# A change to a kernel

A Trainium2 kernel in raw Bass. Each change is traced through the code before it is run; then its result is given, and at the end why.

## The inputs

From the reference program:

~~~python
D_MODEL = 1024
BATCH = 1
SEQ = 256
DEPTH = 2
M_HEADS = 4
M_HEAD_DIM = 256
M_WIDTH = M_HEADS * M_HEAD_DIM
M_CHUNK = 128
CONV_WIDTH = 5
ATT_SLOTS = 8
ATT_HEAD_DIM = 64
ATT_PATTERNS = ((128, 1), (512, 4), (2048, 16))
N_PATTERNS = 3
ATT_HEADS = ATT_SLOTS * N_PATTERNS
ATT_WIDTH = ATT_HEADS * ATT_HEAD_DIM
ATT_OUT = ATT_SLOTS * ATT_HEAD_DIM
D_FF = -(-8 * D_MODEL // (3 * 256)) * 256
DN_ALPHA = (2 * DEPTH) ** 0.25
DN_BETA = (8 * DEPTH) ** -0.25
LN_EPS = 1e-5
NEG = -1e30
IN_SECTIONS = (2 * M_WIDTH, M_WIDTH, M_WIDTH, 4 * M_HEADS, 3 * ATT_WIDTH, 2 * D_MODEL)
N_IN = sum(IN_SECTIONS)
CTX_LEN = 256
GRID_W = 64
N_MIXERS = 4
MLP_HIDDEN = 4 * D_MODEL
N_MOD = 6
NORM_EPS = 1e-6
NEG_INF = -1e30
ATTN_HEADS = 16
ATTN_KV_HEADS = 4
ATTN_GROUP = ATTN_HEADS // ATTN_KV_HEADS
HEAD_DIM = D_MODEL // ATTN_HEADS
WINDOW = 128
ATTN_BLOCK = 128
ROPE_BASE = 10000.0
ROPE_AXIS_DIM = HEAD_DIM // 2
ROPE_FREQS = ROPE_AXIS_DIM // 2
GLA_HEADS = 4
GLA_VAL_DIM = D_MODEL
def setup_inputs(seed=0):
    out = dict(first_inputs(seed))
    for name, value in second_inputs(seed + 1).items():
        if name != "x":
            out[name + "_2"] = value
    return out
def setup_inputs(seed=0):
    import zlib
    import numpy as np
    out = dict(_drawn_inputs(seed))
    spreads = {}
    factors = {'conv_w': 5.326,
     'conv_b': 58.199,
     'gn_w': 8.0,
     'b_ada': 5.21,
     'g_pre_mix_2': 4.575,
     'g_post_mix_2': 6.206,
     'g_pre_mlp_2': 6.005,
     'g_post_mlp_2': 6.824,
     'attn_sink_2': 8.0,
     'gla_gate_bias_2': 3.632,
     'gla_g_norm_2': 40.021}
    for name, (base, spread) in spreads.items():
        noise = np.random.default_rng([zlib.crc32(name.encode()), seed]).standard_normal(out[name].shape)
        drawn = base * np.exp(spread * noise) if base else spread * noise
        out[name] = jnp.asarray(drawn.astype(out[name].dtype))
    for name, factor in factors.items():
        out[name] = (out[name] * factor).astype(out[name].dtype)
    return out
~~~

## The kernel

This version passes the check below. Parts that the changes do not touch are left out, as marked.

~~~python
import concourse.bass as bass
import concourse.mybir as mybir
import numpy as np
from contextlib import ExitStack
F32 = mybir.dt.float32
ALU = mybir.AluOpType
ACT = mybir.ActivationFunctionType
AX = mybir.AxisListType
P = 128
D = 1024
KD = D // P
T = 256
NT = T // P
DEPTH = 2
# ... lines 15 to 40 left out
HP = 256
CK = D + 4
# ... lines 43 to 45 left out
START_ORDER = [0, 4, 1, 5, 2, 6, 3, 7]
# ... lines 47 to 49 left out
ADA_NEXT = list(range(8))
# ... lines 51 to 80 left out
def second_constants():
# ... lines 82 to 84 left out
    first = (i % 32) < 16
# ... lines 86 to 105 left out
def first_constants():
# ... lines 107 to 117 left out
    for tt in range(NT):
        rows = tc[tt * P:tt * P + P]
        for g, (win, dil) in enumerate(PATTERNS):
            cols = np.arange(T) if g == 0 else rows
            d = np.abs(rows[:, None] - cols[None, :])
            seen = (d <= dil * (win // (2 * dil))) & (d % dil == 0)
            first = (0, T, T + P)[g]
            dist[:, tt, first:first + len(cols)] = np.where(seen, -d * float(SLOPES[g, 0] / SLOPES[0, 0]), NEG)
# ... lines 126 to 129 left out
    at, out = 0, {}
# ... lines 131 to 136 left out
M, ARENA = memory([("RING", RING * KH * PW), ("ADAW", ADA_SLOTS * 2 * CK), ("CROW", 3 * CK),
                   ("SMALL", SMALL2), ("CST", max(NCST, 2 * P + 3 * KH * T)),
                   ("ADAC", 6 * KD), ("ADACX", 6 * KD), ("COLS", 3 * KD), ("GROW", 2 * D),
                   ("H", NT * D), ("PAR", NPAR),
                   ("STAT", 32), ("GATE", 288), ("UT", KD * T), ("QK", 16 * T), ("SIG", KD * T), ("AQ", 12 * T),
                   ("AK", 12 * T), ("VM", NT * M_WIDTH), ("VA", NT * A_WIDTH), ("WORK", 12 * T)])
M2, ARENA2 = memory([("X", 4 * D), ("SM2", 384), ("UT2", KD * 2 * T), ("GT2", 32 * 2 * T + 320)])
M2 = {k: v + M["H"] for k, v in M2.items()}
ARENA = max(ARENA, ARENA2 + M["H"])
# ... lines 146 to 148 left out
class Progress:
    phase = ""
    def __init__(self, engine, marks):
        self.engine, self.marks, self.count, self.phase_now = engine, marks, 0, ""
    def step(self, name=None):
        self.count += 1
        if name is not None:
            self.marks[Progress.phase, self.engine, name] = self.count
        return 1
    def drained(self, key):
        if key is None:
            return self.step()
        self.marks[Progress.phase, "drainer", key] = self.engine
        return self.step(key + " drained")
    def at(self, name):
        return self.marks.get((Progress.phase, self.engine, name), 1)
    def start(self, phase):
        self.over()
        Progress.phase, self.count, self.phase_now = phase, 0, phase
# ... lines 168 to 172 left out
def program(nc, a, out, marks):
    with ExitStack() as ctx:
        def sem(name):
            return ctx.enter_context(nc.semaphore(name))
        arena = ctx.enter_context(nc.sbuf_tensor("arena", [P, ARENA], F32))
        banks = [ctx.enter_context(nc.psum_tensor(f"bank{i}", [P, 512], F32)) for i in range(8)]
        pe_of, act_of, dve_of = ({s: sem(f"{e}_done {s}") for s in STAGES} for e in ("pe", "act", "dve"))
        rows1_in, rows2_in = sem("rows1_in"), sem("rows2_in")
# ... lines 181 to 187 stand in the diff
        masks_in, first_free = sem("masks_in"), sem("first_free")
        params_in, prev_in, ranks_in = sem("params_in"), sem("prev_in"), sem("ranks_in")
        small_in, par2_in = sem("small_in"), sem("par2_in")
        PE, AC, DV = (Progress(n, marks) for n in ("pe", "act", "dve"))
        def area(start, *shape):
            n = int(np.prod(shape))
            v = arena[:, start:start + n]
            if len(shape) == 1:
# ... lines 196 to 209 left out
        colA, colB, colT = (area(M["COLS"] + KD * i, KD) for i in range(3))
        grow = area(M["GROW"], 2, D)
        H = area(M["H"], NT, D)
# ... lines 213 to 222 left out
        UT = area(M["UT"], KD, T)
# ... lines 224 to 269 left out
        X = area(M2["X"], 4, D)
# ... lines 271 to 315 left out
        def start_panel(q):
            n = START_ORDER.index(q)
            if n == 0:
                return area(M["CROW"] + CK, 2, CK)
            return area(M["QK"] + (n - 1) * 2 * CK if n < 6 else M["VA"] + (n - 6) * 2 * CK, 2, CK)
# ... lines 321 to 324 left out
        def half_source(job, q):
            return a["w_ada"][job, q * HP:q * HP + HP, :].rearrange("(c p) k -> p c k", p=P)
# ... lines 327 to 340 left out
        def tile(key):
            return banks[marks.get((Progress.phase, "bank", key), 0)]
        block = ctx.enter_context(nc.Block())
        @block.tensor
        def _(pe):
# ... lines 346 to 382 left out
            def drained(key, stage=None):
                stage = stage or Progress.phase
                who = marks.get((stage, "drainer", key))
                if who == "act":
                    pe.wait_ge(act_of[stage], AC.of(stage, key + " drained"))
                if who == "dve":
                    pe.wait_ge(dve_of[stage], DV.of(stage, key + " drained"))
# ... lines 390 to 414 left out
            def half_tiles(keys, ws, n, tt, tiles):
                for key, w in zip(keys, ws):
# ... lines 417 to 419 left out
                    for j in range(2):
                        for i in range(KD):
                            if i % 4 == 0 and j == 0:
                                drained(f"U {tt} {i // 4}")
                            mm(ps[:, j * T + tt * P:j * T + tt * P + P], w[i][:, (2 * n + j) * P:(2 * n + j + 1) * P],
                               UT[:, i, tt * P:tt * P + P], start=(i == 0), stop=(i == KD - 1),
                               done=key if tt and j == 1 and i == KD - 1 else None)
            def gate_row(key, cols, stage=None):
                for half in range(2):
                    ps = open_tile(f"{key} {half}")
                    pe.wait_ge(dve_of[stage or Progress.phase], DV.of(stage or Progress.phase, "next " + key if stage else key))
                    for j in range(4):
                        col = cols[:, 4 * half + j:4 * half + j + 1]
                        mm(ps[:, j * P:j * P + P], col.to_broadcast([P, P]), ident, done=f"{key} {half}" if j == 3 else None)
            def pe_mini(h, s):
# ... lines 435 to 444 left out
                elif s == 1:
# ... lines 446 to 450 left out
                elif s == 2:
# ... lines 452 to 466 left out
            pe.sem_inc(panels_free, RING)
            pe.wait_ge(cst_in, 16)
            for l in range(DEPTH):
# ... lines 470 to 474 left out
                    tile_transposes("T", 0)
                o_keys, v_keys = [f"O {i}" for i in range(4)], [f"VM {i}" for i in range(4)]
                tiles, wides = {}, {}
                def values_of(k, n):
# ... lines 479 to 482 left out
                    mm(tiles[v_keys[n]][:, :], UT[:, k, tt * P:tt * P + P], wides[k][:, PW * (n // 2):PW * (n // 2) + PW],
# ... lines 484 to 494 left out
                    pe.wait_ge(dve_of[f"layer {l - 1}"], DV.of(f"layer {l - 1}", "ln2 1"))
                    tile_transposes("T", 1)
                for k in range(KD):
                    if k not in wides:
                        wides[k] = wide()
                    if l and k % 4 == 0:
# ... lines 501 to 509 stand in the diff
                        for j in range(2):
                            c = M_WIDTH + (2 * n + j) * P
                            mm(tiles[o_keys[n]][:, j * T:j * T + T], wides[k][:, c:c + P], UT[:, k, :],
                               start=(k == 0 and j == 0), stop=(k == KD - 1 and j == 1),
                               done=o_keys[n] if j and k == KD - 1 else None)
                    for n in range(4):
# ... lines 516 to 521 left out
                for tt in range(NT):
                    for i in range(KD):
                        mm(ps[:, tt * 16:tt * 16 + 16], UT[:, i, tt * P:tt * P + P], w_gate[:, i, :],
                           start=(i == 0), stop=(i == KD - 1), done="G" if tt == 1 and i == KD - 1 else None)
                for p in range(4):
                    w = panel()
                    for n in range(2):
                        feature_tiles(f"QK {2 * p + n}", w, n, UT)
# ... lines 530 to 541 left out
                for p in range(6):
                    w = panel()
                    for n in range(2):
                        feature_tiles(f"AQK {2 * p + n}", w, n, UT)
# ... lines 546 to 548 left out
                def va(j, w):
                    g, tt = j // 2, j % 2
                    ps = open_tile(f"VA {j}")
                    for i in range(KD):
                        x = UT[:, i, tt * P:tt * P + P]
                        if g:
                            x = by_residue(UT[:, i, :])[:, tt, :]
                        mm(ps[:, :PW], x, w[i][:, :PW], start=(i == 0), stop=(i == KD - 1),
                           done=f"VA {j}" if i == KD - 1 else None)
                def scores(u):
# ... lines 559 to 561 left out
                    for tt in range(NT):
                        keys = [f"SC {2 * u + e} {tt}" for e in range(2)]
                        tiles = [open_tile(k) for k in keys]
                        for g, (c0, c1, k0) in enumerate(((0, T, 0), (T, T + P, tt * P), (T + P, T + 2 * P, tt * P))):
                            for e in range(2):
                                rows = slice(A_DIM * e, A_DIM * e + A_DIM)
# ... lines 568 to 1076 left out
        def _(act):
            def func(out, x, f, **kw):
                return nc.scalar.activation(out, x, f, **kw)
            def drain(key, out, f=ACT.Copy):
                return nc.scalar.activation(out, tile(key)[:, :out.free_size()], f)
            def modulated(tag, i):
                act.wait_ge(pe_done, PE.at(f"{tag} {i} full"))
                ps = tile(f"{tag} {i}")
                for j in range(2):
                    ft = 2 * i + j
                    func(UT[:, ft, :], ps[:, j * T:j * T + T], ACT.Identity, scale=colA[:, ft:ft + 1],
                        bias=colB[:, ft:ft + 1]).then_inc(
                        act_done, AC.drained(f"{tag} {i}" if j else None))
# ... lines 1090 to 1094 left out
            def context_root(tt):
# ... lines 1096 to 1099 left out
                func(roots[:, 1, 2 + tt:3 + tt], xsq[:, 2 + tt:3 + tt], ACT.Sqrt, scale=1.0 / D, bias=RMS_EPS).then_inc(
                    act_done, AC.step(f"C x root {tt}"))
            def context_modulated(j):
                act.wait_ge(pe_done, PE.at(f"C {j} full"))
                ps = tile(f"C {j}")
                for e in range(2):
                    ft = 2 * j + e
                    func(UT2[:, ft, T:], ps[:, e * T:e * T + T], ACT.Identity, scale=colX[:, 1, ft:ft + 1],
                        bias=adacx[:, 0, ft:ft + 1]).then_inc(act_done, AC.drained(f"C {j}" if e else None))
            def root_of(name, tt):
                act.wait_ge(dve_done, DV.at(f"{name} moments {tt}"))
                func(rstd[:, tt:tt + 1], mv[:, tt, 1:2], ACT.Sqrt, bias=LN_EPS).then_inc(act_done, AC.step(f"{name} root {tt}"))
            def tile_modulated(tag, tt, hs):
                for h in hs:
                    act.wait_ge(pe_done, PE.at(f"{tag} {tt} {h} full"))
                    ps = tile(f"{tag} {tt} {h}")
                    for e in range(4):
                        ft = 4 * h + e
                        func(UT[:, ft, tt * P:tt * P + P], ps[:, e * P:e * P + P], ACT.Identity, scale=colA[:, ft:ft + 1],
                            bias=colB[:, ft:ft + 1]).then_inc(act_done, AC.drained(f"{tag} {tt} {h}" if e == 3 else None))
            def root(name):
                act.wait_ge(dve_done, DV.at(name + " moments"))
                func(rstd[:, :], mv[:, :, 1], ACT.Sqrt, bias=LN_EPS).then_inc(act_done, AC.step(name + " root"))
            def act_mini(h, s):
                if s == 0:
                    act.wait_ge(dve_done, DV.at(f"negmax {h}"))
                    for j in range(4):
                        func(Am[:, j // 2, j % 2, :], Am[:, j // 2, j % 2, :], ACT.Exp, bias=small[:, 1, j:j + 1]).then_inc(
                            act_done, AC.step())
                    func(small[:, 3, :], small[:, 2, :], ACT.Exp, scale=-1.0).then_inc(act_done, AC.step(f"exp {h}"))
                elif s == 1:
# ... lines 1131 to 1135 left out
                elif s == 2:
                    root(f"head {h}")
            def layer_params(l):
                act.dma_start(area(par, NPAR), a["params"][l]).then_inc(params_in, 16)
                if l:
                    act.dma_start(rows[:, :, :].rearrange("p a b -> p (a b)"),
                                  a["ln_prev"][l].partition_broadcast(P)).then_inc(prev_in, 16)
            layer_params(0)
            for l in range(DEPTH):
                AC.start(f"layer {l}")
# ... lines 1146 to 1160 stand in the diff
                    act.wait_ge(dve_of[f"layer {l - 1}"], DV.of(f"layer {l - 1}", "ln2 1"))
                    tile_modulated("T", 1, (0,))
                for nj in range(8):
                    if nj < 4:
                        act.wait_ge(pe_done, PE.at(f"O {nj} full"))
                        drain(f"O {nj}", SIG[:, 2 * nj:2 * nj + 2, :].rearrange("p a b -> p (a b)"), ACT.Sigmoid).then_inc(
# ... lines 1167 to 1179 left out
                func(gw[:, 1, :], gw[:, 0, :], ACT.Exp, scale=-1.0).then_inc(act_done, AC.step())
                act.wait_ge(act_done, AC.count)
                func(gw[:, 2, :], gw[:, 1, :], ACT.Ln, bias=1.0).then_inc(act_done, AC.step("softplus"))
# ... lines 1183 to 1207 left out
                def exponentials_of(u):
                    for n in (2 * u, 2 * u + 1):
                        act.wait_ge(dve_done, DV.at(f"slot negmax {n}"))
                        for tt in range(NT):
                            func(SC[n % 2][:, tt, :], SC[n % 2][:, tt, :], ACT.Exp, scale=A_DIM ** -0.5,
                                bias=att[:, n % 2, 1, tt:tt + 1], accum_out=att[:, n % 2, 2, tt:tt + 1]).then_inc(
# ... lines 1214 to 1261 left out
                act.wait_ge(dve_done, DV.at("cols U"))
# ... lines 1263 to 1295 left out
            def x_root(tag, at, tt):
# ... lines 1297 to 1300 left out
                func(roots[:, 1, tt:tt + 1], xsq[:, tt:tt + 1], ACT.Sqrt, scale=1.0 / D, bias=RMS_EPS).then_inc(
                    act_done, AC.step(f"{tag} x root {tt}"))
            def fast_half(tag, at, nh):
# ... lines 1304 to 1311 left out
                func(aux1[:, :2 * nh // P], ssq[:, 0, :2 * nh // P], ACT.Identity, scale=1.0 / D, bias=RMS_EPS).then_inc(
                    act_done, AC.step(f"{tag} first half"))
            def fast_roots(tag, at, nh, n, after):
# ... lines 1315 to 1323 left out
                for tt in tts:
                    func(roots[:, 0, tt:tt + 1], ssq[:, 1, tt:tt + 1], ACT.Sqrt, scale=1.0 / D, bias=aux1[:, tt:tt + 1]).then_inc(
# ... lines 1326 to 1330 left out
            def norm_roots(tag, at, tiles_, after, evict=None):
# ... lines 1332 to 1334 left out
                func(aux1[:, :tiles_], ssq[:, 0, :tiles_], ACT.Identity, scale=1.0 / D, bias=RMS_EPS).then_inc(
                    act_done, AC.step(f"{tag} first half"))
                for tt in range(tiles_):
                    squares(tag, at, tt, 1)
                    act.wait_ge(act_done, AC.count)
                    func(roots[:, 0, tt:tt + 1], ssq[:, 1, tt:tt + 1], ACT.Sqrt, scale=1.0 / D, bias=aux1[:, tt:tt + 1]).then_inc(
# ... lines 1341 to 1348 left out
            def modulated2(tag, tt, sec):
                act.wait_ge(pe_done, PE.at(f"{tag} {tt} 0 full"))
                ps = tile(f"{tag} {tt} 0")
                for ft in range(4):
                    func(UT2[:, ft, tt * P:tt * P + P], ps[:, ft * P:ft * P + P], ACT.Identity,
                        scale=colX[:, tt // 2, ft:ft + 1], bias=(adacx if tt >= 2 else adac)[:, sec, ft:ft + 1]).then_inc(
# ... lines 1355 to 1393 left out
            for tt in range(NT):
                act.wait_ge(dve_of[last], DV.of(last, f"x {tt}"))
                act.wait_ge(act_done, AC.count)
                func(csq, H[:, tt, :], ACT.Square, accum_out=xsq[:, tt:tt + 1]).then_inc(act_done, AC.step(f"X x squares {tt}"))
                act.wait_ge(act_done, AC.count)
                func(roots[:, 1, tt:tt + 1], xsq[:, tt:tt + 1], ACT.Sqrt, scale=1.0 / D, bias=RMS_EPS).then_inc(
                    act_done, AC.step(f"X x root {tt}"))
            for tt, h in ((0, 0), (0, 1), (1, 0)):
                act.wait_ge(pe_done, PE.at(f"X {tt} {h} full"))
                ps = tile(f"X {tt} {h}")
                for e in range(4):
                    ft = 4 * h + e
                    func(UT2[:, ft, tt * P:tt * P + P], ps[:, e * P:e * P + P], ACT.Identity, scale=colX[:, 0, ft:ft + 1],
                        bias=adac[:, 0, ft:ft + 1]).then_inc(act_done, AC.drained(f"X {tt} {h}" if e == 3 else None))
# ... lines 1408 to 1422 left out
            def latent_exps(t, e):
# ... lines 1424 to 1430 left out
                func(st_[:, 3, :], st_[:, 1, :], ACT.Exp, bias=sinks[:, n:n + 1]).then_inc(act_done, AC.step(f"hexp {t} {e}"))
            def context_exps(t, e):
# ... lines 1433 to 1437 left out
                for tt in range(2):
                    func(con[:, tt, :], ps[:, tt * T:tt * T + T], ACT.Exp, scale=HD ** -0.5,
                        bias=st_[:, 1, 2 + tt:3 + tt], accum_out=st_[:, 2, 2 + tt:3 + tt]).then_inc(
# ... lines 1441 to 1488 left out
            def biased(h):
                if h:
                    act.wait_ge(dve_done, DV.at(f"gsum {h - 1}"))
                for d in range(2):
                    act.wait_ge(pe_done, PE.at(f"Z {h} {d} full"))
                    ps = tile(f"Z {h} {d}")
                    func(gZ[:, d, :], ps[:, :], ACT.Identity, bias=g_bias[:, d, h:h + 1]).then_inc(
                        act_done, AC.drained(f"Z {h} {d}"))
            def decays(h):
                lo = gL[:, h % 2, :, :].rearrange("p a b -> p (a b)")
                act.wait_ge(dve_done, DV.at(f"gabs {h}"))
                func(lo, lo, ACT.Exp, scale=-1.0).then_inc(act_done, AC.step())
                act.wait_ge(act_done, AC.count)
                func(lo, lo, ACT.Ln, bias=1.0).then_inc(act_done, AC.step(f"gln {h}"))
            def exponentials(h):
                act.wait_ge(dve_done, DV.at(f"gargs {h}"))
                b = gL[:, h % 2, :, :]
                func(gKI[:, 0, :], b[:, 0, :T], ACT.Exp, scale=-1.0 / G_TAU).then_inc(act_done, AC.step())
                func(gKI[:, 1, :], gQD[:, 1, :], ACT.Exp, scale=-1.0 / G_TAU).then_inc(act_done, AC.step())
                func(gQD[:, 0, :], b[:, 0, :T], ACT.Exp, scale=1.0 / G_TAU).then_inc(act_done, AC.step())
                func(gKE[:, 0, :], gKE[:, 0, :], ACT.Exp, scale=-1.0 / G_TAU).then_inc(act_done, AC.step())
                func(gKE[:, 1, :], b[:, 1, :], ACT.Exp, scale=1.0 / G_TAU).then_inc(act_done, AC.step())
                act.wait_ge(act_done, AC.count)
                func(gQD[:, 1, :], gQD[:, 1, :], ACT.Exp, scale=1.0 / G_TAU).then_inc(act_done, AC.step())
                func(gdec[:, :, 0:4], gends[:, h % 2, :, :], ACT.Exp, scale=1.0 / G_TAU).then_inc(act_done, AC.step(f"gexp {h}"))
# ... lines 1514 to 1533 left out
            def gq(h):
                act.wait_ge(pe_done, PE.at(f"GQ {h} full"))
                ps = tile(f"GQ {h}")
                func(gQT[:, h, :], ps[:, :T], ACT.Copy, scale=G_DK ** -0.5).then_inc(act_done, AC.drained(f"GQ {h}"))
# ... lines 1538 to 1540 left out
            for h in range(G_HEADS):
# ... lines 1542 to 1564 left out
                func(gst[:, 2:4], gst[:, 0:2], ACT.Sqrt, scale=1.0 / G_DV, bias=RMS_EPS).then_inc(act_done, AC.step(f"groot {h}"))
# ... lines 1566 to 1582 left out
        def _(dve):
            V = nc.vector
            st = {"ada": 0}
            def tt_(out, x, y, op):
                return V.tensor_tensor(out, x, y, op)
            def ts(out, x, s1, s2, op0, op1=None):
                return V.tensor_scalar(out, x, s1, s2, op0, op1) if op1 is not None else V.tensor_scalar(out, x, s1, None, op0)
            def stt(out, x, s, y, op0, op1, **kw):
                return V.scalar_tensor_tensor(out=out, in0=x, scalar=s, in1=y, op0=op0, op1=op1, **kw)
            def ada(q, n, conds, cols=(0, 1)):
                if cols[0] == 0:
                    dve.wait_ge(ada_in[n % ADA_SLOTS], 16 * (n // ADA_SLOTS + 1))
                products(adaw[:, n % ADA_SLOTS], q, conds, cols)
                if cols[-1] == 1:
                    dve.wait_ge(dve_done, DV.count)
                    dve.sem_inc(ada_free, 1)
            def products(w, q, conds, cols=(0, 1)):
                for c in cols:
                    for i, (tag, at) in enumerate(conds):
                        last = i == len(conds) - 1
                        dst = (adacx if tag.endswith("x") else adac)[:, q // 4, 2 * (q % 4) + c:2 * (q % 4) + c + 1]
                        if not last:
                            dve.wait_ge(dve_done, DV.count)
                        elif i:
                            dve.wait_ge(dve_done, DV.count)
# ... lines 1608 to 1614 stand in the diff
                ts(colT[:, c], adac[:, sec + 1, c], 1.0, None, ALU.add).then_inc(dve_done, DV.step())
                dve.wait_ge(dve_done, DV.count)
                tt_(colA[:, c], colT[:, c], g, ALU.mult).then_inc(dve_done, DV.step())
                tt_(colB[:, c], colT[:, c], b, ALU.mult).then_inc(dve_done, DV.step())
                dve.wait_ge(dve_done, DV.count)
                tt_(colB[:, c], colB[:, c], adac[:, sec, c], ALU.add).then_inc(
                    dve_done, DV.step(f"cols {tag}" if at is None else f"cols {tag} {at}"))
            def modulated(tag, i):
                dve.wait_ge(pe_done, PE.at(f"{tag} {i} full"))
                ps = tile(f"{tag} {i}")
                for j in range(2):
                    ft = 2 * i + j
                    ts(UT[:, ft, :], ps[:, j * T:j * T + T], colA[:, ft:ft + 1], colB[:, ft:ft + 1], ALU.mult, ALU.add).then_inc(
                        dve_done, DV.drained(f"{tag} {i}" if j else None))
            def affine(tag):
                dve.wait_ge(pe_done, PE.at(f"{tag} 1 1 full"))
                for tt in range(NT):
                    tt_(H[:, tt, :], H[:, tt, :], rows[:, 0, :], ALU.mult).then_inc(dve_done, DV.step())
                dve.wait_ge(dve_done, DV.count)
                for tt in range(NT):
                    tt_(H[:, tt, :], H[:, tt, :], rows[:, 1, :], ALU.add).then_inc(
                        dve_done, DV.step(f"h {tag}" if tt else None))
            def moments(tt):
                for half in range(2):
                    o = 12 * tt + 6 * half
                    V.bn_stats(stats[:, o:o + 6], H[:, tt, PW * half:PW * half + PW]).then_inc(dve_done, DV.step())
            def reciprocal_root(r, root, v, t):
                V.reciprocal(r, root).then_inc(dve_done, DV.step())
# ... lines 1643 to 1648 left out
            def inverse_root(r, root, v, t):
                V.reciprocal(r, root).then_inc(dve_done, DV.step())
# ... lines 1651 to 1655 left out
            def normalise_tile(name, tt):
                c = slice(tt, tt + 1)
                dve.wait_ge(dve_done, DV.count)
                V.bn_aggr(mv[:, tt, :], stats[:, 12 * tt:12 * tt + 12]).then_inc(dve_done, DV.step(f"{name} moments {tt}"))
                dve.wait_ge(dve_done, DV.count)
                ts(var[:, c], mv[:, tt, 1:2], LN_EPS, None, ALU.add).then_inc(dve_done, DV.step())
                dve.wait_ge(act_done, AC.at(f"{name} root {tt}"))
# ... lines 1663 to 1665 left out
                ts(H[:, tt, :], H[:, tt, :], mv[:, tt, 0:1], rstd[:, c], ALU.subtract, ALU.mult).then_inc(
                    dve_done, DV.step(f"{name} {tt}"))
            def tile_modulated(tag, tt, hs):
                for h in hs:
                    dve.wait_ge(pe_done, PE.at(f"{tag} {tt} {h} full"))
                    ps = tile(f"{tag} {tt} {h}")
                    for e in range(4):
                        ft = 4 * h + e
                        ts(UT[:, ft, tt * P:tt * P + P], ps[:, e * P:e * P + P], colA[:, ft:ft + 1], colB[:, ft:ft + 1],
                           ALU.mult, ALU.add).then_inc(dve_done, DV.drained(f"{tag} {tt} {h}" if e == 3 else None))
            def normalise(name):
                dve.wait_ge(dve_done, DV.count)
                for tt in range(NT):
                    V.bn_aggr(mv[:, tt, :], stats[:, 12 * tt:12 * tt + 12]).then_inc(
                        dve_done, DV.step(name + " moments" if tt else None))
                dve.wait_ge(dve_done, DV.count)
                ts(var, mv[:, :, 1], LN_EPS, None, ALU.add).then_inc(dve_done, DV.step())
                dve.wait_ge(act_done, AC.at(name + " root"))
                dve.wait_ge(dve_done, DV.count)
                reciprocal_root(rstd[:, :], rstd[:, :], var, newton)
                dve.wait_ge(dve_done, DV.count)
                for tt in range(NT):
                    ts(H[:, tt, :], H[:, tt, :], mv[:, tt, 0:1], rstd[:, tt:tt + 1], ALU.subtract, ALU.mult).then_inc(
                        dve_done, DV.step(name if tt else None))
# ... lines 1690 to 1702 left out
            def make_diag(h):
                if h:
                    dve.wait_ge(pe_done, PE.at(f"A {h - 1} full"))
                for j in range(4):
                    ts(diag[:, j, :], ident, aB[:, 0, j // 2, j % 2, h:h + 1], None, ALU.mult).then_inc(
                        dve_done, DV.step(f"diag {h}" if j == 3 else None))
            def dve_mini(h, s):
                if s == 0:
# ... lines 1711 to 1721 left out
                    ts(small[:, 1, :], small[:, 0, :], -1.0, None, ALU.mult).then_inc(dve_done, DV.step(f"negmax {h}"))
# ... lines 1723 to 1740 left out
                    for tt in range(NT):
                        ts(Pm[:, tt, :], Am[:, 0, tt, :], small[:, 6, tt:tt + 1], None, ALU.mult).then_inc(dve_done, DV.step())
# ... lines 1743 to 1746 left out
                elif s == 2:
# ... lines 1748 to 1752 left out
                    for tt in range(NT):
                        V.bn_aggr(mv[:, tt, :], stats[:, 6 * tt:6 * tt + 6]).then_inc(
                            dve_done, DV.step(f"head {h} moments" if tt else None))
                    dve.wait_ge(dve_done, DV.count)
                    ts(var, mv[:, :, 1], LN_EPS, None, ALU.add).then_inc(dve_done, DV.step())
                    dve.wait_ge(act_done, AC.at(f"head {h} root"))
# ... lines 1759 to 1761 left out
                    for tt in range(NT):
                        ts(hn[:, tt, :], ps[:, tt * T:tt * T + T], mv[:, tt, 0:1], rstd[:, tt:tt + 1], ALU.subtract,
# ... lines 1764 to 1766 left out
                elif s == 3:
# ... lines 1768 to 1776 left out
            def gain_columns(tag, which, sec, both):
                for x in range(2 if both else 1):
                    ts(colX[:, x, :], (adacx if x else adac)[:, sec + 1, :], 1.0, None, ALU.add).then_inc(dve_done, DV.step())
# ... lines 1780 to 1784 left out
            def diagonal(tag, dg, sq, root, r, tt, n=1):
                for i in range(n):
                    c = slice(i, i + 1)
                    dve.wait_ge(act_done, AC.at(f"{tag} x squares {tt + i}"))
                    dve.wait_ge(dve_done, DV.count)
                    ts(mean_sq[:, 1:2], sq[:, c], 1.0 / D, RMS_EPS, ALU.mult, ALU.add).then_inc(dve_done, DV.step())
                    dve.wait_ge(act_done, AC.at(f"{tag} x root {tt + i}"))
                    dve.wait_ge(dve_done, DV.count)
                    inverse_root(r[:, c], root[:, c], mean_sq[:, 1:2], newton2[:, 1:2])
                    ts(dg[:, i, :], ident, r[:, c], -0.5, ALU.mult, ALU.mult).then_inc(dve_done, DV.step(f"dg {tag} {tt + i}"))
            def normalise_affine(name, tt):
                c = slice(tt, tt + 1)
                dve.wait_ge(dve_done, DV.count)
                V.bn_aggr(mv[:, tt, :], stats[:, 12 * tt:12 * tt + 12]).then_inc(dve_done, DV.step(f"{name} moments {tt}"))
                dve.wait_ge(dve_done, DV.count)
                ts(var[:, c], mv[:, tt, 1:2], LN_EPS, None, ALU.add).then_inc(dve_done, DV.step())
                if tt == 0:
                    dve.wait_ge(prev_in, 16 * DEPTH)
                stt(H[:, tt, :], H[:, tt, :], mv[:, tt, 0:1], rows[:, 0, :], ALU.subtract, ALU.mult).then_inc(
                    dve_done, DV.step())
                dve.wait_ge(act_done, AC.at(f"{name} root {tt}"))
# ... lines 1806 to 1808 left out
                stt(H[:, tt, :], H[:, tt, :], rstd[:, c], rows[:, 1, :], ALU.mult, ALU.add).then_inc(
# ... lines 1810 to 1812 left out
            dve.sem_inc(ada_free, ADA_SLOTS)
            def ada_turn(q, conds, cols=(0, 1)):
                n = st["ada"]
                st["ada"] += cols[-1] == 1
                ada(q, n, conds, cols)
            for l in range(DEPTH):
                DV.start(f"layer {l}")
                stage = f"layer {l}"
# ... lines 1821 to 1848 stand in the diff
                    affine("T")
                for q in turns[:ADA_EARLY[l]]:
                    ada_turn(q, [("ada", 0)])
                    if q == 11:
                        gate("g1")
                turns = turns[ADA_EARLY[l]:]
                dve.wait_ge(pe_done, PE.at("G full"))
# ... lines 1856 to 1864 left out
                for n in range(8):
# ... lines 1866 to 1871 left out
                    for j in range(2):
                        ts(cb[j], ps[:, j * T:j * T + T], w[j][:, 2:3], conv_b[:, 2 * n + j:2 * n + j + 1], ALU.mult,
# ... lines 1874 to 1891 left out
                    if turns[0] < 20:
                        ada_turn(turns.pop(0), [("ada", 0)])
# ... lines 1894 to 1905 left out
                for u in range(SLOTS // 2):
                    for n in (2 * u, 2 * u + 1):
# ... lines 1908 to 1918 left out
                        ts(att[:, n % 2, 1, :], att[:, n % 2, 0, :], -A_DIM ** -0.5, None, ALU.mult).then_inc(
                            dve_done, DV.step(f"slot negmax {n}"))
                    for n in (2 * u, 2 * u + 1):
# ... lines 1922 to 1924 left out
                        for tt in range(NT):
                            ts(SC[n % 2][:, tt, :], SC[n % 2][:, tt, :], att[:, n % 2, 3, tt:tt + 1], None, ALU.mult).then_inc(
# ... lines 1927 to 1994 left out
            def post(tag, at, tiles_, rows_used, rows_sem, n, after=None, dg=None, evict=None, z=None):
# ... lines 1996 to 2009 left out
                for tt in range(tiles_):
# ... lines 2011 to 2013 left out
                    dve.wait_ge(act_done, AC.at(f"{tag} first half"))
# ... lines 2015 to 2018 left out
                    dve.wait_ge(act_done, AC.at(f"{tag} root {tt}"))
# ... lines 2020 to 2096 left out
            def fast_mlp(tag, l, nh, between, post):
# ... lines 2098 to 2154 left out
                def scaled(n):
# ... lines 2156 to 2160 left out
                    dve.wait_ge(act_done, AC.at(f"{tag} out first half"))
                    stt(mean_sq[:, :t], ssq[:, 1, c0:c1], 1.0 / D, aux1[:, c0:c1], ALU.mult, ALU.add).then_inc(dve_done, DV.step())
                    dve.wait_ge(act_done, AC.at(f"{tag} out root {tts[-1]}"))
# ... lines 2164 to 2186 left out
            ts(sink8, sinks, HD ** 0.5, None, ALU.mult).then_inc(dve_done, DV.step())
# ... lines 2188 to 2204 left out
            def masked(t, e):
# ... lines 2206 to 2220 left out
                ts(st_[:, 1, :], st_[:, 0, :], sink8[:, n:n + 1], -HD ** -0.5, ALU.max, ALU.mult).then_inc(
                    dve_done, DV.step(f"hmax {t} {e}"))
            def probabilities(t, e):
# ... lines 2224 to 2231 left out
                for tt in range(2):
                    ts(lat[:, tt, :], lat[:, tt, :], st_[:, 5, tt:tt + 1], None, ALU.mult).then_inc(dve_done, DV.step())
                for tt in range(2):
                    ts(con[:, tt, :], con[:, tt, :], st_[:, 5, 2 + tt:3 + tt], None, ALU.mult).then_inc(
# ... lines 2236 to 2295 left out
            def arguments(h):
# ... lines 2297 to 2301 left out
                ts(gKE[:, 0, T:], b[:, 0, T:], b[:, 0, 2 * T - 1:2 * T], None, ALU.subtract).then_inc(
                    dve_done, DV.step(f"gargs {h}"))
            def products_of(h):
# ... lines 2305 to 2312 left out
                for e in range(2):
# ... lines 2314 to 2322 left out
                    ts(kl[:, e, :], k[:, e, :], other, None, ALU.mult).then_inc(dve_done, DV.step())
                    tt_(gdec[:, e, 4:5], gdec[:, e, 2 * e:2 * e + 1], gdec[:, e, 2 * e + 1:2 * e + 2], ALU.mult).then_inc(
                        dve_done, DV.step(f"gprep {h}" if e else None))
            for n, q in enumerate(ADA_LATER[:12]):
                ada_turn(q, [("ada", 1)])
# ... lines 2328 to 2334 left out
            for h in range(G_HEADS):
# ... lines 2336 to 2359 left out
                ts(mean_sq, gst[:, 0:2], 1.0 / G_DV, RMS_EPS, ALU.mult, ALU.add).then_inc(dve_done, DV.step())
# ... lines 2361 to 2363 left out
                for tt in range(NT):
                    ts(gHN[:, tt, :], ps[:, tt * T:tt * T + T], gst[:, 4 + tt:5 + tt], None, ALU.mult).then_inc(
# ... lines 2366 to 2381 left out
                 area(G0 + 3584, 2, D))
            def last_turn(at):
                if at < 4:
                    ada_turn(ADA_TAIL[at], [("ada", 1)])
                    if at == 3:
                        gate("g2")
            fast_mlp("mlp", 1, P, last_turn, (2, (1,), rows2_in, 16 * (DEPTH + 2), None, None))
# ... lines 2389 to 2398 stand in the diff
                if n == RING - 1:
                    sp.dma_start(cst[:, 4 * P:], a["consts"][:, 4 * P:]).then_inc(masks_in, 16)
                    sp.dma_start(area(M["SMALL"], SMALL2), a["small"]).then_inc(small_in, 16)
            for tt in range(NT):
                sp.wait_ge(dve_of["gla"], DV.of("gla", f"mlp out x {tt}"))
                sp.dma_start(out[tt * P:tt * P + P, :], X[:, tt, :]).then_inc(out_done, 16)
# ... lines 2405 to 2412 stand in the diff
            jobs = [(l if q in ADA_LATER else l + 1, q) for l in range(DEPTH + 1) for q in ADA_LATER + ADA_NEXT]
            for n, (job, q) in enumerate(jobs + [(DEPTH + 1, q) for q in ADA_LATER]):
                pool.wait_ge(ada_free, n + 1)
                pool.dma_start(adaw[:, n % ADA_SLOTS], half_source(job, q)).then_inc(ada_in[n % ADA_SLOTS], 16)
def host_layout(inputs):
    def tiles(v):
        v = np.asarray(v)
# ... lines 2420 to 2437 left out
    w_ada, b_ada = (np.concatenate([f[n] for n in names]) for names in (("w_ada", "w_mod_2"), ("b_ada", "b_mod_2")))
    ada = np.zeros((2 * DEPTH, 6 * D, CK), np.float32)
    ada[:, :, :D] = np.swapaxes(w_ada, 1, 2)
    ada[:, :, D] = b_ada
# ... lines 2442 to 2456 left out
    return {
# ... lines 2458 to 2465 left out
        "w_ada": ada,
# ... lines 2467 to 2480 left out
~~~

## The check

Each version is built for the chip and then run in the instruction-level simulator with its race detector on. The run must end, and the outputs must be finite and agree with the reference within bounds. A version can fail by a data race, a semaphore race, a deadlock, NaN or inf, wrong values, a read of memory that it has not written, or a refusal by the build. The simulator fills memory that was never written with NaN and refuses most reads of bytes that still belong to an earlier tile.

## Change 1, to the kernel above

~~~diff
--- before.py
+++ after.py
@@ -181,7 +181,7 @@
         panel_in = [sem(f"panel{i}_in") for i in range(RING)]
         panels_free = sem("panels_free")
         ada_in = [sem(f"ada{i}_in") for i in range(ADA_SLOTS)]
-        start_in = [sem(f"start{q}_in") for q in ADA_NEXT]
+        start_in = [sem(f"start{ft}_in") for ft in range(KD)]
         ada_free = sem("ada_free")
         x_in, cst_in, out_done = sem("x_in"), sem("cst_in"), sem("out_done")
         c_in = [sem(f"c{i}_in") for i in range(2)]
@@ -501,9 +501,11 @@
                         drained(f"T 1 {k // 4}")
                         drained(f"T 0 {k // 4}")
                     elif l == 0 and k == 0:
+                        pe.wait_ge(act_done, AC.at("mod 0"))
+                    elif l == 0 and k == 1:
                         drained("T 0")
-                    elif l == 0 and k % 2 == 0:
-                        pe.wait_ge(dve_done, DV.at(f"mod {k // 2}"))
+                    elif l == 0:
+                        pe.wait_ge(dve_done, DV.at(f"mod {k}"))
                     for n in range(4):
                         if k == 0:
                             tiles[o_keys[n]] = open_tile(o_keys[n])
@@ -1146,15 +1148,17 @@
                 stage = f"layer {l}"
                 pe_done, act_done, dve_done = pe_of[stage], act_of[stage], dve_of[stage]
                 if l == 0:
+                    root("x")
                     act.wait_ge(c_in[0], 16)
                     func(csig[0], crow[:, 0, :D], ACT.Sigmoid).then_inc(act_done, AC.step("sigmoid 0"))
-                    root("x")
                     for i in range(1, 4):
                         act.wait_ge(pe_done, PE.at(f"T {i} full"))
                         drain(f"T {i}", UT[:, 2 * i:2 * i + 2, :].rearrange("p a b -> p (a b)")).then_inc(
                             act_done, AC.drained(f"T {i}"))
-                    act.wait_ge(dve_done, DV.at("cols T 0"))
-                    modulated("T", 0)
+                    for ft in range(2):
+                        act.wait_ge(dve_done, DV.at(f"cols T {ft}"))
+                        func(UT[:, ft, :], tile("T 0")[:, ft * T:ft * T + T], ACT.Identity, scale=colA[:, ft:ft + 1],
+                            bias=colB[:, ft:ft + 1]).then_inc(act_done, AC.drained("T 0") if ft else AC.step("mod 0"))
                 else:
                     act.wait_ge(dve_of[f"layer {l - 1}"], DV.of(f"layer {l - 1}", "cols T"))
                     tile_modulated("T", 0, (0, 1))
@@ -1608,7 +1612,7 @@
                         stt(w[:, c, :] if last else junk, w[:, c, :], 1.0, crow[:, at, :], ALU.mult, ALU.mult,
                             accum_out=dst).then_inc(dve_done, DV.step(f"{tag} {q}"))
             def columns(tag, sec, at=None):
-                c = slice(0, KD) if at is None else slice(2 * at, 2 * at + 2)
+                c = slice(0, KD) if at is None else slice(at, at + 1)
                 g = ln_cols[:, 0 if tag == "T" else 2, c]
                 b = ln_cols[:, 1 if tag == "T" else 3, c]
                 dve.wait_ge(dve_done, DV.count)
@@ -1821,28 +1825,28 @@
                 pe_done, act_done, dve_done = pe_of[stage], act_of[stage], dve_of[stage]
                 turns = list(ADA_LATER)
                 if l == 0:
+                    for tt in range(NT):
+                        dve.wait_ge(x_in, 16 * tt + 16)
+                        moments(tt)
+                    normalise("x")
                     dve.wait_ge(act_done, AC.at("sigmoid 0"))
                     tt_(crow[:, 0, :D], crow[:, 0, :D], csig[0], ALU.mult).then_inc(dve_done, DV.step())
-                    dve.wait_ge(x_in, 16)
-                    for tt in range(NT):
-                        moments(tt)
-                    normalise("x")
-                    for i in range(4):
-                        for q in (i, 4 + i):
-                            dve.wait_ge(start_in[q], 16)
-                            products(start_panel(q), q, [("ada", 0)])
-                            if q == START_ORDER[0]:
-                                dve.wait_ge(dve_done, DV.count)
-                                dve.sem_inc(first_free, 1)
-                        if i == 0:
+                    dve.wait_ge(dve_done, DV.count)
+                    for ft in range(KD):
+                        dve.wait_ge(start_in[ft], 32)
+                        for q in (ft // 2, 4 + ft // 2):
+                            products(start_panel(q), q, [("ada", 0)], (ft % 2,))
+                        if ft == 1:
+                            dve.wait_ge(dve_done, DV.count)
+                            dve.sem_inc(first_free, 1)
+                        if ft == 0:
                             dve.wait_ge(params_in, 16)
-                        columns("T", 0, i)
-                        if i:
-                            dve.wait_ge(act_done, AC.at(f"T {i} drained"))
+                        columns("T", 0, ft)
+                        if ft >= 2:
+                            dve.wait_ge(act_done, AC.at(f"T {ft // 2} drained"))
                             dve.wait_ge(dve_done, DV.count)
-                            for ft in (2 * i, 2 * i + 1):
-                                ts(UT[:, ft, :], UT[:, ft, :], colA[:, ft:ft + 1], colB[:, ft:ft + 1], ALU.mult,
-                                   ALU.add).then_inc(dve_done, DV.step(f"mod {i}"))
+                            ts(UT[:, ft, :], UT[:, ft, :], colA[:, ft:ft + 1], colB[:, ft:ft + 1], ALU.mult,
+                               ALU.add).then_inc(dve_done, DV.step(f"mod {ft}"))
                 else:
                     tile_modulated("T", 1, (1,))
                     dve.wait_ge(prev_in, l * 16)
@@ -2389,10 +2393,15 @@
             DV.over()
         @block.sync
         def _(sp):
+            for tt in range(NT):
+                sp.dma_start(H[:, tt, :], a["x"][tt * P:tt * P + P, :]).then_inc(x_in, 16)
             sp.dma_start(crow[:, 0, :], a["conds"][0].partition_broadcast(P)).then_inc(c_in[0], 16)
-            sp.dma_start(H[:, :, :], a["x"].rearrange("(t p) n -> p t n", p=P)).then_inc(x_in, 16)
             sp.dma_start(cst[:, :4 * P], a["consts"][:, :4 * P]).then_inc(cst_in, 16)
             for n, (l, w, k0, k, c0, cols) in enumerate(half_panels()):
+                if n < KD:
+                    for q in (n // 2, 4 + n // 2):
+                        first = q * HP + (n % 2) * P
+                        sp.dma_start(start_panel(q)[:, n % 2, :], a["w_ada"][0, first:first + P, :]).then_inc(start_in[n], 16)
                 sp.wait_ge(panels_free, n + 1)
                 src = a[w][l, k0 * P:(k0 + k) * P, c0:c0 + cols].rearrange("(k p) n -> p k n", p=P)
                 sp.dma_start(slot(n, k, cols), src).then_inc(panel_in[n % RING], 16)
@@ -2405,8 +2414,6 @@
             sp.wait_ge(out_done, 16 * NT)
         @block.gpsimd
         def _(pool):
-            for q in START_ORDER:
-                pool.dma_start(start_panel(q), half_source(0, q)).then_inc(start_in[q], 16)
             pool.wait_ge(first_free, 1)
             pool.dma_start(crow[:, 1:3, :].rearrange("p a k -> p (a k)"),
                            a["conds"][1:3].rearrange("a k -> (a k)").partition_broadcast(P)).then_inc(c_in[1], 16)
~~~

### Trace

1. Hunks in order.
 - `start_in`: eight semaphores, now indexed by feature tile ft instead of panel q.
 - PE, layer 0: k=0 waits ACT's "mod 0", k=1 waits "T 0" drained, k≥2 waits DVE's "mod k". Touches UT and the "T 0" bank.
 - ACT: `root("x")` moves ahead of the sigmoid; `modulated("T", 0)` is unrolled with one column wait per ft.
 - `columns`: slice of one column instead of two (colT, colA, colB).
 - DVE, layer 0: moments and normalise come first, `x_in` is waited at 16 then 32, products run per ft, `first_free` is signalled after ft 1.
 - SP: x is loaded by two DMAs on `x_in`; sixteen start blocks [128, CK] are interleaved with the panels.
 - Pool: the start loads are removed.

2. `start_in` and the products. For n from 0 to 7, SP sends two blocks, `for q in (n // 2, 4 + n // 2)`, into `start_panel(q)[:, n % 2, :]`. n=0: q 0 and 4, chunk 0. n=3: q 1 and 5, chunk 1. n=7: q 3 and 7, chunk 1. Source rows begin at q·256 + (n%2)·128, which is chunk c of the old `(c p) k -> p c k`. Both DMAs raise `start_in[n]`, and DVE waits for 32, the full sum of both. The DMA page says only a full count proves landing; 32 is full here, so sharing this semaphore does no harm.

3. Do the products land in the right columns? `dst` is `[:, q // 4, 2 * (q % 4) + c]`. For ft=3: q=1, c=1 gives section 0 column 3; q=5 gives section 1 column 3. `columns("T", 0, 3)` reads section 1 and section 0 at column 3, behind its `dve.wait_ge(dve_done, DV.count)`. All operands become [128, 1], which is legal in SBUF. crow is multiplied by csig, and the added `dve.wait_ge(dve_done, DV.count)` before the loop covers that write, replacing the ordering normalise used to give.

4. Could `first_free` come too early? Panel 0 lies at CROW+CK. Its chunk 0 is used at ft 0 and chunk 1 at ft 1. After ft 1, DVE waits for its count, then increments. Pool writes `crow[:, 1:3, :]` only after that, so nothing overlaps.

5. Panels in QK and VA. Places 1 to 5 span 10·1028 = 10280 floats, inside QK+SIG+AQ+AK = 12288. SIG is written by ACT after "O n full", which needs k=7, which needs "mod 7", which follows every product in DVE's waited order. The later loads therefore meet no early writer among the printed lines.

6. The ACT/DVE exchange. DVE normalises x and needs "x root"; ACT now does `root("x")` first, then the sigmoid; DVE waits "sigmoid 0" afterwards. No cycle forms. With the old ACT order and the new DVE order there would be none either.

7. "T 0" lost its `PE.at("T 0 full")` wait. ACT still waits for "T 1 full" to "T 3 full" before reading `tile("T 0")`. The TensorE page says matmuls complete in program order, so "T 1 full" implies "T 0 full" if T 0 is issued first. The issuing loop is among lines left out; the order cannot be read, and no fault is charged to it.

8. PE. k=0 reads UT[:, 0, :], covered by "mod 0". The eight O and VM tiles opened at k=0 may include T 0's bank; the bank-claiming code is left out. If it waits for "T 0 drained", that needs only ft 1, i.e. start block 1, and not PE. k=1 waits that same drain. k=2 waits "mod 2", written after "T 1 drained". k=7 waits "mod 7". Each row of UT is covered by the matching wait.

9. Can SP block itself? Block n precedes `sp.wait_ge(panels_free, n + 1)`; PE gives RING at the start. If RING were below 8, a late block would wait for an early panel's release. The wide panels appear to be consumed by k, so panel 0's release needs "mod 0" and perhaps ft 1, already sent when RING is at least 2. RING's value is left out, but no cycle shows.

10. `x_in`. SP issues, with nothing between them:
`sp.dma_start(H[:, tt, :], ...).then_inc(x_in, 16)` for tt=0 and tt=1. DVE executes `dve.wait_ge(x_in, 16 * tt + 16)`, so 16 for tt=0, then `moments(0)` reads H[:, 0, :]. Can 16 be reached without DMA 0 being complete? Each DMA covers 128 partitions, so it runs on 16 engines and each engine adds one when its own share lands. With, say, 12 increments from DMA 0 and 4 from DMA 1, the value is 16 while four engines' shares of tile 0 are still outstanding. SP puts no wait between the two issues, and the DMA page states exactly that two in-flight DMAs on one semaphore let the lower wait pass too soon. Same-queue issue is not completion order either.

11. Does anything else close that? The second wait, 32, is a full sum and, of the two `moments` calls, guards only tile 1's. `moments(0)` is the first instruction after the first wait; nothing earlier on DVE depends on the load. The old code had one DMA and one wait of 16, so this intermediate threshold is new. Unlike `start_in`, where the wait is for the whole sum, the wait for 16 can be met by either DMA's increments.

12. Weighing. Places, columns, panel reuse and the engine handshakes close on printed lines, apart from the unseen T order, bank claim and RING. The remaining fault is the wait for 16 on `x_in`, met first, at the very start of DVE's program. It is an ambiguous wait rather than a wrong index; a detector that examines semaphores should report it as such before the possible stale read of H. The forecast is a semaphore race. The remaining doubt is whether the simulator treats DMAs on one queue as completing in order.

Verdict before the run: it fails with a semaphore race (chance of passing: 24 in 100).

### Result

The version failed with a semaphore race.

~~~text
SemaphoreRace: DVE (I-9007) waits for semaphore $133 x_in >= 16, which can be met by SP (I-13092) (incremented it to 16) and also by SP (I-13093) (incremented it to 32): on hardware the wait may pass after either.
~~~

## Trying a fix

Step 10 found this fault: I-13092 and I-13093 are SP's two x loads on `x_in`, and I-9007 is DVE's wait for 16. A repair can let that wait count only tile 0's load. One semaphore per tile does so and keeps the split.

~~~diff
--- before.py
+++ after.py
@@ -184,5 +184,6 @@
         start_in = [sem(f"start{ft}_in") for ft in range(KD)]
         ada_free = sem("ada_free")
-        x_in, cst_in, out_done = sem("x_in"), sem("cst_in"), sem("out_done")
+        x_in = [sem(f"x{tt}_in") for tt in range(NT)]
+        cst_in, out_done = sem("cst_in"), sem("out_done")
         c_in = [sem(f"c{i}_in") for i in range(2)]
         masks_in, first_free = sem("masks_in"), sem("first_free")
@@ -1827,5 +1828,5 @@
                 if l == 0:
                     for tt in range(NT):
-                        dve.wait_ge(x_in, 16 * tt + 16)
+                        dve.wait_ge(x_in[tt], 16)
                         moments(tt)
                     normalise("x")
@@ -2395,5 +2396,5 @@
         def _(sp):
             for tt in range(NT):
-                sp.dma_start(H[:, tt, :], a["x"][tt * P:tt * P + P, :]).then_inc(x_in, 16)
+                sp.dma_start(H[:, tt, :], a["x"][tt * P:tt * P + P, :]).then_inc(x_in[tt], 16)
             sp.dma_start(crow[:, 0, :], a["conds"][0].partition_broadcast(P)).then_inc(c_in[0], 16)
             sp.dma_start(cst[:, :4 * P], a["consts"][:, :4 * P]).then_inc(cst_in, 16)
~~~

Each x semaphore now has one DMA and one wait for its full 16, so neither load can satisfy the other's wait. The patch costs one more semaphore, and an unprinted use of `x_in` would break on the list, though none is expected. The larger doubt is a second fault behind the first, in the dropped "T 0 full" wait or the interleaved start blocks. Their printed counts close, so a pass is the likelier outcome. Chance of passing: 82 in 100.

The patched version passed the check.

The pass confirms that a wait for the full 16 on `x_in[tt]`, raised by one load, cures the fault, though the patched version was not run on a chip. It adds no wait, costs one more semaphore and gives up nothing of the change: the loads still go out together, and `moments(0)` may start before tile 1 lands. No printed line shows another wait of this kind to mend. The pass does not prove the unseen T order, bank claim or RING.

## Why change 1 failed

The deciding rule is on the Trainium skill's page on DMA bandwidth and descriptors: with two DMAs in flight on one semaphore, a wait below their joint total can pass before the first has fully landed, because the engines post their increments independently. The original kernel was protected by one load of all of H and one wait for its full 16. On a chip, by that page, `bn_stats` could read stale bytes of H and spoil the mean and variance of tile 0.

The trace in hindsight. Steps 10 and 11 decided it, and they hold.

Two side claims are false. Step 8 says the "T 0" drain "needs only ft 1, i.e. start block 1, and not PE". On ACT that drain stands behind `act.wait_ge(pe_done, PE.at(f"T {i} full"))` for i from 1 to 3, which PE must signal, and behind ft 0 as well. Step 9's "If RING were below 8" is off by one: the last block, block 7, is issued after the wait for 7 and before the wait for 8, so a block waits for a panel's release only if RING is below 7.

Steps 7, 8 and 9 lean on left-out lines: the order of the T transposes, the bank claim and RING. The patched version leaves those places alone and passes, so no fault shows there in the simulator. The first result also settles the doubt in step 12: the checker does not take two DMAs from SP as completing in order.

To carry over. When one load on a semaphore is split into several in flight together, check each wait against the sum of all increments that can arrive by then: a wait for less than that sum does not identify which load landed, so give each tile waited for separately its own semaphore, or have the issuing engine wait for the full count of one load, and let the consumer's wait for that load be passed, before it issues the next. An increment that the wait does not count is safe when it is ordered after the wait or after the increments that the wait counted.
